# A change to a kernel

A Trainium2 kernel in Tile. Each change is traced through the code before it is run; then its result is given, and at the end why.

## The inputs

From the reference program:

~~~python
D_MODEL = 1024
BATCH = 1
SEQ = 512
DEPTH = 1
MEM_LEN = 256
MIX_WIDTH = D_MODEL
GDN_HEADS = 4
GDN_HEAD_DIM = 128
GDN_WIDTH = GDN_HEADS * GDN_HEAD_DIM
CFM_WIDTH = MIX_WIDTH - GDN_WIDTH
GDN_SHORT_CONV = 4
CHUNK = 64
CFM_KERNEL = 31
XATTN_HEADS = 4
XATTN_HEAD_DIM = D_MODEL // XATTN_HEADS
D_FF = 2816
FFN_CONV = 3
EPS = 1e-6
IN_COLS = 4 * GDN_WIDTH + 2 * GDN_HEADS + 2 * CFM_WIDTH
DEPTH_2 = 2
N_A_LAYERS = DEPTH_2 // 2
N_B_LAYERS = DEPTH_2 - N_A_LAYERS
RET_HEADS = 4
RET_QK_DIM = 256
RET_V_DIM = 512
RET_WIDTH = RET_HEADS * RET_V_DIM
RET_QK_WIDTH = RET_HEADS * RET_QK_DIM
RET_CHUNK = 128
ROPE_BASE = 10000.0
SB_HEADS = 8
SB_QK_DIM = 128
SB_V_DIM = 256
SB_QK_WIDTH = SB_HEADS * SB_QK_DIM
SB_WIDTH = SB_HEADS * SB_V_DIM
SB_BLOCK = 128
_drawn_inputs = setup_inputs
def setup_inputs(seed=0):
    out = dict(first_inputs(seed))
    for name, value in second_inputs(seed + 1).items():
        if name != "x":
            out[name + "_2"] = value
    return out
def setup_inputs(seed=0):
    import zlib
    import numpy as np
    out = dict(_drawn_inputs(seed))
    spreads = {}
    factors = {'cfm_ln_b': 3.114,
     'ffn_conv_b': 2.749,
     'ret_norm_post_2': 5.823,
     'kv_norm_2': 6.609,
     'sb_norm_pre_2': 6.175,
     'sb_norm_post_2': 6.991}
    for name, (base, spread) in spreads.items():
        noise = np.random.default_rng([zlib.crc32(name.encode()), seed]).standard_normal(out[name].shape)
        drawn = base * np.exp(spread * noise) if base else spread * noise
        out[name] = __import__('jax').numpy.asarray(drawn.astype(out[name].dtype))
    for name, factor in factors.items():
        out[name] = (out[name] * factor).astype(out[name].dtype)
    return out
~~~

## The kernel

This version passes the check below. Parts that the changes do not touch are left out, as marked.

~~~python
import math
from collections import deque
from contextlib import ExitStack
import numpy as np
import concourse.bass as bass
import concourse.tile as tile
from concourse import mybir
F32 = mybir.dt.float32
F32R = mybir.dt.float32r
I32 = mybir.dt.int32
AF = mybir.ActivationFunctionType
ALU = mybir.AluOpType
PSUM = bass.MemoryType.PSUM
P = 128
T = 512
NTB = 4
D = 1024
NKB = 8
EPS = 1e-6
MEM = 256
GH = 4
# ... lines 22 to 26 left out
for _n, _c in (("convw", 48), ("gnorm", 1), ("cfmw", 124), ("cfmb", 4), ("lng", 4), ("lnb", 4),
               ("fcw", 132), ("fcb", 44), ("kvn", 8), ("sbn", 8), ("alog", 4), ("dtb", 4),
               ("g0", 8), ("g2", 8), ("g4", 8), ("memg", 8), ("retg", 8)):
# ... lines 30 to 34 left out
for _n, _c in (("ident", 128), ("cum", 128), ("ones", 128), ("neg", 128), ("m1", 128), ("lvl", 6 * 64),
               ("sbn1", 128), ("sbb", 128)):
    _KCOLS[_n] = (_nk, _nk + _c)
    _nk += _c
NKC = _nk
def shape_constants():
    k = np.zeros((P, NKC), np.float32)
    i = np.arange(P)
    def put(n, a):
        k[:, _KCOLS[n][0]:_KCOLS[n][1]] = a
    put("ident", np.eye(P))
# ... lines 46 to 52 stand in the diff
        lv.append(((i[:, None] // s) % 2 == 1) & (i[:, None] // (2 * s) == m[None, :] // s))
    put("lvl", np.concatenate(lv, 1))
    put("sbn1", (i[None, :] >= i[:, None]))
    put("sbb", (i[None, :] < i[:, None]))
    half = 128
    inv = (np.float32(1.0) / (np.float32(10000.0) ** (np.arange(half, dtype=np.float32) / np.float32(half)))).astype(np.float32)
    ang = (np.arange(T, dtype=np.float32)[:, None] * inv[None, :]).astype(np.float32)
    rope = np.concatenate([np.cos(ang).T, np.sin(ang).T], 1).astype(np.float32)
    d = np.zeros((4, P, T), np.float32)
    tt = np.arange(T)
    for h in range(4):
        lg = math.log1p(-2.0 ** (-5 - h))
        diff = tt[None, :] - i[:, None]
        d[h] = np.where(diff >= 0, np.exp(lg * np.maximum(diff, 0)), 0.0) / 16.0
    return k, rope, d
def lay_a(w, starts):
    K = w.shape[0]
    return np.ascontiguousarray(np.stack(
        [w[:, s:s + P].reshape(K // P, P, P).transpose(1, 0, 2).reshape(P, K) for s in starts]))
def lay_b(w, order):
    return np.ascontiguousarray(np.stack(
        [w[kg * 256:kg * 256 + 256, c:c + 512].reshape(2, P, 512).transpose(1, 0, 2).reshape(P, 1024)
         for kg, c in order]))
def lay_all(inp):
    f = {n: np.asarray(a) for n, a in inp.items()}
    col = lambda v: v.reshape(-1, P).T
    w_in = f["w_in"][0]
# ... lines 80 to 85 left out
    cf = 2056
# ... lines 87 to 116 left out
    cols = {
# ... lines 118 to 128 left out
    o["kc"], o["rope"], o["rd"] = shape_constants()
    return {n: np.ascontiguousarray(a) for n, a in o.items()}
class Fill:
    def __init__(self):
        self.q = deque()
    def add(self, g):
        self.q.append(g)
    def take(self, us):
        while us > 0 and self.q:
            try:
                us -= next(self.q[0])
            except StopIteration:
                self.q.popleft()
    def drain(self):
        self.take(1e9)
def run(g):
    for _ in g:
        pass
def block_kernel(ctx, tc, i, out, upto=5):
    nc = tc.nc
    PE, ACT, DVE, GP = nc.tensor, nc.scalar, nc.vector, nc.gpsimd
    ctx.enter_context(tc.manual_schedule(engines={mybir.EngineType.PE}))
    const = ctx.enter_context(tc.tile_pool(name="const", bufs=1))
    wp = ctx.enter_context(tc.tile_pool(name="w", bufs=1))
    xp = ctx.enter_context(tc.tile_pool(name="x", bufs=1))
# ... lines 154 to 160 stand in the diff
        return U((P, n), F32R, name + "h"), U((P, n), F32R, name + "l")
    def H4(name):
        return up.tile([P, D], F32, tag="h", bufs=4, name=name)
    def ACC(name="acc"):
        return pp.tile([P, 512], F32, tag="acc", bufs=5, name=name)
# ... lines 166 to 178 stand in the diff
        return cols[:, a:b] if k is None else cols[:, a + k:a + k + 1]
    def K(n, a0=0, a1=None):
        a, b = _KCOLS[n]
        return kc[:, a + a0:(b if a1 is None else a + a1)]
    ident = K("ident")
    V = {}
    def f32(ap):
        return ap.bitcast(F32) if ap.dtype != F32 else ap
    def weight(src, name, view, scale=None):
        raw = wp.tile([P, 1024], F32, tag="raw", bufs=NRAW, name="raw_" + name)
        nc.sync.dma_start(raw, src)
        hi = wp.tile([P, 1024], F32R, tag="whi", bufs=NW, name="hi_" + name)
        lo = wp.tile([P, 1024], F32R, tag="wlo", bufs=NW, name="lo_" + name)
        if scale is None:
            ACT.copy(hi, raw)
            DVE.tensor_tensor(lo, raw, f32(hi), op=ALU.subtract)
        else:
            w = 1024 // len(scale)
            for k, s in enumerate(scale):
                q = slice(k * w, (k + 1) * w)
                ACT.activation(hi[:, q], raw[:, q], AF.Copy, scale=s)
                DVE.scalar_tensor_tensor(lo[:, q], raw[:, q], s, f32(hi[:, q]), op0=ALU.mult, op1=ALU.subtract)
        c = P if view == "a" else 512
        return (hi.rearrange("p (k c) -> p k c", c=c), lo.rearrange("p (k c) -> p k c", c=c))
    def split(src, hi, lo):
        ACT.copy(hi, src)
        DVE.tensor_tensor(lo, src, f32(hi), op=ALU.subtract)
    def mm3(ps, a, b, start, stop):
        PE.matmul(ps, a[0], b[0], start=start, stop=False)
        PE.matmul(ps, a[0], b[1], start=False, stop=False)
        PE.matmul(ps, a[1], b[0], start=False, stop=stop)
# ... lines 210 to 213 left out
    def dense_a(ps, w, x, cs=slice(None)):
        for k in range(NKB):
            mm3(ps[:, cs], kx(w, k), (x[0][:, k, cs], x[1][:, k, cs]), k == 0, k == NKB - 1)
            if k % 2:
                yield 1.3
    def dense_first(blocks, box, x):
        for hf in range(2):
            box["turn"](hf)
            for w, ps in blocks:
                run(dense_a(ps, w, x, slice(hf * 256, hf * 256 + 256)))
    def tokens_b(ps, wsrc, w0, nk, lhs, name, scale=None, kgs=None):
        for kg in (range(nk // 2) if kgs is None else kgs):
            w = weight(wsrc[w0 + kg], name, "b", None if scale is None else scale[2 * kg:2 * kg + 2])
            for tb in range(len(ps)):
                for k in range(2):
                    kk = 2 * kg + k
                    mm3(ps[tb], lhs(kk, tb), kx(w, k), kk == 0, kk == nk - 1)
                yield 1.3
    def xl(x):
        return lambda k, tb: (x[0][:, k, tb * P:(tb + 1) * P], x[1][:, k, tb * P:(tb + 1) * P])
    def rsqrt(x, n, a, b, name="rs", x1=None):
        v, hx, y, q = (col([P, n], name + "_" + c) for c in "vhyq")
# ... lines 236 to 242 stand in the diff
        for _ in range(3):
            if n == 1:
                DVE.tensor_scalar(q, y, y, hx, op0=ALU.mult, op1=ALU.mult)
            else:
                DVE.tensor_tensor(q, y, y, op=ALU.mult)
# ... lines 248 to 265 stand in the diff
            pt = AUX(name + "_pt").rearrange("p (k t) -> p k t", k=2)
            for q in range(2):
                for t in range(2):
                    PE.transpose(pt[:, q, t * P:(t + 1) * P],
                                 hs2[t][(kb + q) // 4][:, ((kb + q) % 4) * P:((kb + q) % 4 + 1) * P], ident)
            if gcol is None:
                d = (slice(None), slice(kb, kb + 2), slice(c0, c0 + 256))
                split(pt, x[0][d], x[1][d])
            else:
                for q in range(2):
                    d = (slice(None), kb + q, slice(c0, c0 + 256))
                    ACT.activation(x[0][d], pt[:, q, :], AF.Copy, scale=C(gcol, kb + q))
                    DVE.scalar_tensor_tensor(x[1][d], pt[:, q, :], C(gcol, kb + q), f32(x[0][d]),
                                             op0=ALU.mult, op1=ALU.subtract)
    def new_x(name, n=T):
        return (xp.tile([P, NKB, n], F32R, tag="xhi", name=name + "hi"),
                xp.tile([P, NKB, n], F32R, tag="xlo", name=name + "lo"))
    def gload(ap, name):
        g = [U(name=name + "a"), U(name=name + "b")]
        for k in range(2):
# ... lines 286 to 293 stand in the diff
            h = V["h"][tb]
            yg = []
            for k in range(2):
# ... lines 297 to 309 stand in the diff
        def turn(self, hf):
            if self.x is None:
                self.x = new_x(self.name)
            turn_pair([self.hs.pop(2 * hf), self.hs.pop(2 * hf + 1)], self.x, hf * 256, self.gcol, self.name)
    def first_blocks(bd, wsrc, names, scale=None):
        blocks = []
        bd.turn(0)
        for q, n in enumerate(names):
            blocks.append((weight(wsrc[q], n, "a", None if scale is None else scale[q]), ACC(n)))
            run(dense_a(blocks[-1][1], blocks[-1][0], bd.x, slice(0, 256)))
        bd.turn(1)
        for w, ps in blocks:
            run(dense_a(ps, w, bd.x, slice(256, 512)))
            yield ps
    def out_half_then_tok(wsrc, lhs, nk, bd, name, w0=0, ys=None, first=None):
        ps, g = first if first is not None else begin_half(wsrc, lhs, nk, name, w0)
        run(g)
        y0 = []
        for tb in range(NTB):
            if ys is None:
                y0.append(U(name=name + "ys"))
                ACT.copy(y0[tb], ps[tb])
            else:
                y0.append(ys[0][tb])
                DVE.tensor_tensor(y0[tb], y0[tb], ps[tb], op=ALU.add)
        ws = [weight(wsrc[w0 + nk // 2 + q], name + "v%d" % q, "b") for q in range(nk // 2)]
        for tb in range(NTB):
            p1 = ACC(name + "y1")
            for kk in range(nk):
                mm3(p1, lhs(kk, tb), kx(ws[kk // 2], kk % 2), kk == 0, kk == nk - 1)
            if ys is not None:
                DVE.tensor_tensor(ys[1][tb], ys[1][tb], p1, op=ALU.add)
                p1 = ys[1][tb]
            bd.post(tb, [y0[tb], p1])
    def begin_half(wsrc, lhs, nk, name, w0=0):
        ps = [ACC(name + "y0") for _ in range(NTB)]
# ... lines 346 to 374 stand in the diff
        pab = AUX("pab")
        for k in range(NKB):
# ... lines 377 to 384 stand in the diff
            pt = AUX("pabt", (P, 32))
            for c in range(4):
                PE.transpose(pt[:, c * 8:c * 8 + 8], sab[0:8, c * P:(c + 1) * P], ident[0:8, 0:8])
            ptv = pt.rearrange("p (c e) -> p c e", e=8)
            DVE.tensor_tensor(v16(AL), ptv[:, :, 0:4], bc4(C("dtb")), op=ALU.add)
            ACT.activation(v16(BE), ptv[:, :, 4:8], AF.Sigmoid)
            DVE.tensor_scalar(T0, AL, -1.0, None, op0=ALU.mult)
            DVE.tensor_tensor(T0, T0, AL, op=ALU.min)
            ACT.activation(T0, T0, AF.Exp)
            ea = col([P, 4], "ea")
            ACT.activation(ea, C("alog"), AF.Exp)
            DVE.tensor_scalar(T1, T0, 2.0, None, op0=ALU.add)
            DVE.reciprocal(T1, T1)
            DVE.tensor_tensor(T0, T0, T1, op=ALU.mult)
            DVE.tensor_tensor(T1, T0, T0, op=ALU.mult)
            DVE.tensor_scalar(T2, T1, 1.0 / 15, 1.0 / 13, op0=ALU.mult, op1=ALU.add)
            for n in (11, 9, 7, 5, 3, 1):
                DVE.tensor_tensor(T2, T2, T1, op=ALU.mult)
                DVE.tensor_scalar(T2, T2, 1.0 / n, None, op0=ALU.add)
            DVE.scalar_tensor_tensor(T2, T2, 2.0, T0, op0=ALU.mult, op1=ALU.mult)
            DVE.scalar_tensor_tensor(T2, AL, 0.0, T2, op0=ALU.max, op1=ALU.add)
            DVE.scalar_tensor_tensor(v16(G), v16(T2), -1.0, bc4(ea), op0=ALU.mult, op1=ALU.mult)
        def decay2():
            pg = AUX("pgc", (P, 32))
            PE.matmul(pg[:, 0:16], K("cum"), G, start=True, stop=True)
            PE.matmul(pg[:, 16:32], K("ones"), G, start=True, stop=True)
            DVE.tensor_copy(GC, pg[:, 0:16])
            DVE.tensor_tensor(KD, pg[:, 16:32], GC, op=ALU.subtract)
            ACT.activation(EGL, pg[:, 16:32], AF.Exp)
# ... lines 414 to 433 stand in the diff
            for d in range(1, 4):
                DVE.scalar_tensor_tensor(a[:, d:], ps[:, :T - d], C("convw", blk * 4 + 3 - d), a[:, d:],
# ... lines 436 to 466 stand in the diff
            return a[:, c * 4:c * 4 + 4].unsqueeze(2).broadcast_to((P, 4, n))
        def rows(src, c, name):
            pr = AUX(name)
# ... lines 470 to 507 stand in the diff
        half = lambda t, c: t[c // 2][:, (c % 2) * 512:(c % 2) * 512 + 512]
# ... lines 509 to 524 stand in the diff
            at = U(name="AT")
            DVE.tensor_tensor(at, pq, E[c], op=ALU.mult)
            AT[c], Um[c] = at, um
            F.take(2.5)
        for c in range(4):
            pm = AUX("mt")
            for hd in range(4):
                PE.transpose(hv(pm)[:, hd, :], hv(half(M, c))[:, hd, :], ident)
            ACT.copy(half(Ti, c), pm)
        for lv in range(6):
# ... lines 535 to 541 stand in the diff
                for q in range(2):
                    for hd in range(4):
                        PE.matmul(plv[:, q, hd, :], hv(Um[pr * 2 + q])[:, hd, :],
                                  even(hv(half(Ti, pr * 2 + q))[:, hd, :]), start=True, stop=True)
                xx = U(name="X")
# ... lines 547 to 553 stand in the diff
                for q in range(2):
                    for hd in range(4):
# ... lines 556 to 562 stand in the diff
                    PE.transpose(hv(pm)[:, hd, :], hv(half(Ti, c))[:, hd, :], ident)
                ACT.copy(half(M, c), pm)
        pre_ = {}
        def pre(c):
# ... lines 567 to 573 stand in the diff
            if c < 3:
                kd = U(name="kd")
                DVE.tensor_tensor(hv(kd), hv(pk), bch(KD, c), op=ALU.mult)
            pv = AUX("vt")
            for hd in range(4):
                PE.transpose(hv(pv)[:, hd, :], vh[hd][:, cs(c)], ident)
# ... lines 580 to 629 stand in the diff
                if c:
                    PE.matmul(hv(pvn)[:, hd, :], hv(wT)[:, hd, :], hv(S)[:, hd, :], start=False, stop=True)
            vn = U(name="vn")
            ACT.copy(vn, pvn)
            if pend:
                next(pend, None)
            F.take(1.5)
            if c < 3:
                pS = AUX("S")
                for hd in range(4):
                    PE.matmul(hv(pS)[:, hd, :], hv(kd)[:, hd, :], hv(vn)[:, hd, :], start=True, stop=True)
                Sn = U(name="S")
                if c:
                    DVE.tensor_tensor(hv(Sn), hv(S), bch(EGL, c), op=ALU.mult)
                    DVE.tensor_tensor(Sn, Sn, pS, op=ALU.add)
                else:
                    DVE.tensor_copy(Sn, pS)
            po = ACC("o")
            for hd in range(4):
                if c:
# ... lines 650 to 666 stand in the diff
                    PE.matmul(pc[:, c:c + 1], ca[b][:, c * P:(c + 1) * P], K("ones", 0, 1), start=b == 0, stop=b == 3)
            mu = col([P, 4], "lnmu")
            DVE.tensor_scalar(mu, pc, 1.0 / 512, None, op0=ALU.mult)
            yield 1
            pr = AUX("lnmr")
            for c in range(4):
                PE.transpose(pr[:, c * P:(c + 1) * P], mu[:, c:c + 1].broadcast_to((P, P)), ident)
            sqs = []
            for b in range(4):
                DVE.tensor_tensor(ca[b], ca[b], pr, op=ALU.subtract)
                sq = U(name="lnsq")
                ACT.activation(sq, ca[b], AF.Square)
                sqs.append(sq)
            yield 4
            pc = AUX("lnv", (P, 4))
            for c in range(4):
                for b in range(4):
                    PE.matmul(pc[:, c:c + 1], sqs[b][:, c * P:(c + 1) * P], K("ones", 0, 1), start=b == 0, stop=b == 3)
            r = rsqrt(pc, 4, 1.0 / 512, EPS, "ln")
            yield 3
            pr = AUX("lnr")
            for c in range(4):
                PE.transpose(pr[:, c * P:(c + 1) * P], r[:, c:c + 1].broadcast_to((P, P)), ident)
            for b in range(4):
                DVE.tensor_tensor(ca[b], ca[b], pr, op=ALU.mult)
                ACT.activation(ca[b], ca[b], AF.Silu, scale=C("lng", b), bias=C("lnb", b))
                o = UR("c")
# ... lines 694 to 727 stand in the diff
            ps = ACC("mk")
            for q in range(2):
                w = weight(i["xa_k"][b + q], "mk", "a")
                for us in dense_a(ps[:, q * MEM:(q + 1) * MEM], w, x):
                    yield us / 2
            split(ps, kh, kl)
            for q in range(2):
                kT.append((kh[:, q * MEM:(q + 1) * MEM], kl[:, q * MEM:(q + 1) * MEM]))
    def memory_v(x, v):
        for hf in range(2):
            ps = [ACC("mv") for _ in range(2)]
            yield from tokens_b(ps, i["xa_v"], hf * 4, 8, xl(x), "mv")
# ... lines 740 to 742 left out
    def stage2(bd, kT, v):
        q = {}
        oT = {}
# ... lines 746 to 748 left out
        def qblk(b):
            ps = ACC("xq")
            run(dense_a(ps, weight(i["xa_q"][b], "xq", "a"), bd.x))
# ... lines 752 to 783 left out
        def pv(hd):
            for e in range(2):
                po = AUX("xo")
# ... lines 787 to 792 left out
        for b, ps in enumerate(first_blocks(bd, i["xa_q"], ["xq"] * 4)):
# ... lines 794 to 809 left out
        F = Fill()
# ... lines 811 to 818 left out
    def stage3(bx, bd):
# ... lines 820 to 829 left out
        def glu(b, c0, c1):
            ACT.activation(c0, c0, AF.Silu)
            DVE.tensor_tensor(c0, c0, c1, op=ALU.mult)
            m[b] = UR("m")
            split(c0, *m[b])
# ... lines 835 to 842 left out
        for n, ps in enumerate(first_blocks(bx, i["f_up"], ["up"] * 4)):
# ... lines 844 to 862 left out
    def out_add(ys, wsrc, w0, lhs, bd, name, ws=None):
        if ws is None:
            ws = [weight(wsrc[w0 + q], name, "b") for q in range(4)]
        for tb in range(NTB):
# ... lines 867 to 881 left out
    def stage4(bx, bd):
# ... lines 883 to 897 left out
        def av(hd, v, sc, on):
            for tb in range(NTB):
                po = AUX("ro")
# ... lines 901 to 932 left out
        pend = None
        for hd in range(4):
# ... lines 935 to 942 left out
            else:
                o_, oT_ = on, []
                qk_heads(hd, lambda n: [turn(o_[k], oT_) for k in ((0, 1), (2, 3), (), ())[n]])
                pend = out_add(ys, i["r_out"], (hd - 1) * 4, lambda k, tb, oT_=oT_: kx(oT_[tb], k), None, "ro")
# ... lines 947 to 963 left out
            on = []
# ... lines 965 to 973 left out
            else:
# ... lines 975 to 977 left out
                oT = []
# ... lines 979 to 1010 left out
    def stage5(bx, bd):
# ... lines 1012 to 1017 left out
        pend = None
# ... lines 1019 to 1021 left out
        for p in range(4):
# ... lines 1023 to 1031 left out
            W, wts, sgs, oT = {}, {}, {}, []
# ... lines 1033 to 1062 left out
            def pv(hd):
                for e in range(2):
                    po = AUX("so")
# ... lines 1066 to 1084 left out
            for tb in range(NTB):
                v.append(UR("sv"))
# ... lines 1087 to 1096 left out
            pend = out_add(ys, i["s_out"], p * 4, lambda k, tb, oT=oT: cut(oT[k], tb * P, (tb + 1) * P),
                           bd if p == 3 else None, "so")
        run(pend)
    lhs, kT, v = stage1()
    b1 = Boundary(gload(i["norm_g"][1], "gp"), "g2", "x2", upto == 1)
    out_half_then_tok(i["w_out"], lhs, 8, b1, "wo")
    if upto < 2:
        return
    lhs, first = stage2(b1, kT, v)
    b2 = Boundary(gload(i["norm_g"][3], "gp"), "g4", "x3", upto == 2)
    out_half_then_tok(i["xa_o"], lhs, 8, b2, "xo", first=first)
    if upto < 3:
        return
    b3 = Boundary(gload(i["norm_g"][5], "gp"), "retg", "x4", upto == 3)
# ... lines 1111 to 1117 stand in the diff
    b5 = Boundary(gload(i["sb_post"][0], "gp"), None, "x6", True)
    stage5(b4, b5)
def kernel(**inputs):
    import concourse.bacc as _bacc
    from concourse.bass_utils import run_bass_kernel_spmd as _run
    nc = _bacc.Bacc("TRN2", target_bir_lowering=False, num_devices=1)
    arrays, args = {}, {}
    for name, a in lay_all(inputs).items():
        arrays[f"in_{name}_dram"] = a
        args[name] = nc.dram_tensor(f"in_{name}_dram", a.shape, mybir.dt.from_np(a.dtype), kind="ExternalInput").ap()
    out = nc.dram_tensor("out_0_dram", (T, D), F32, kind="ExternalOutput").ap()
# ... lines 1129 to 1131 left out
    return r.results[0]["out_0_dram"].reshape(1, T, D)
~~~

## The check

Each version is built for the chip and then run in the instruction-level simulator with its race detector on. The run must end, and the outputs must be finite and agree with the reference within bounds. A version can fail by a data race, a semaphore race, a deadlock, NaN or inf, wrong values, a read of memory that it has not written, or a refusal by the build. The simulator fills memory that was never written with NaN and refuses most reads of bytes that still belong to an earlier tile. Tile gives a tile its slot at its first write; tiles of one tag take their slots in the order in which the code first writes them, while other ready work may be reordered; a deadlock over slots is found when the kernel is built. The race detector takes semaphore waits and drains, with what follows from them, as order. Queue order serves between TensorE's matmuls and transposes, except in the row-tile case below; on another engine it does not order a compute instruction's write after an earlier compute instruction's read, whatever the distance. It also counts as data races, when nothing orders them, two engines on one PSUM bank and 32-partition quadrant, reads included; two matmuls from different row tiles of one tiling mode into one bank and quadrant; and two Pool instructions in which different Q7 cores both read or both write the same 16 partitions, the cores being counted from each operand's start partition. A wait on an engine's compute instruction covers its earlier compute instructions. Most reads of SBUF or PSUM bytes last written under another tensor's name are refused, padding included.

## Change 1, to the kernel above

~~~diff
--- before.py
+++ after.py
@@ -46,7 +46,7 @@
     put("cum", (i[:, None] <= i[None, :]))
     put("ones", 1.0)
     put("neg", np.where(i[None, :] >= i[:, None], 0.0, -1e30))
-    put("m1", (i[:, None] % 2 == 0) & (i[None, :] == i[:, None] + 1))
+    put("m1", -1.0 * ((i[:, None] % 2 == 0) & (i[None, :] == i[:, None] + 1)))
     m = np.arange(64)
     lv = []
     for s in (2, 4, 8, 16, 32, 64):
@@ -154,7 +154,8 @@
     up = ctx.enter_context(tc.tile_pool(name="u", bufs=1))
     sp = ctx.enter_context(tc.tile_pool(name="s", bufs=1))
     pp = ctx.enter_context(tc.tile_pool(name="ps", bufs=1, space=PSUM))
-    NU, NW, NRAW = 44, 6, 3
+    NU, NW, NRAW, FI = 44, 6, 3, 1
+    NC = {1: 40, 2: 16, 4: 16, 6: 4, 8: 8, 16: 4}
     def U(shape=(P, 512), dt=F32, name="u"):
         return up.tile(list(shape), dt, tag="u", bufs=NU, name=name)
     def UR(name, n=512):
@@ -166,13 +167,15 @@
     def AUX(name="aux", shape=(P, 512)):
         return pp.tile(list(shape), F32, tag="aux", bufs=3, name=name)
     def col(shape, name="c"):
-        return sp.tile(list(shape), F32, tag="c%d" % int(np.prod(shape[1:])), bufs=8, name=name)
+        return sp.tile(list(shape), F32, tag="c%d" % int(np.prod(shape[1:])), bufs=NC[int(np.prod(shape[1:]))], name=name)
     cols = const.tile([P, NCOL], F32, name="cols")
     kc = const.tile([P, NKC], F32, name="kc")
-    def load_h(eng):
+    eps = const.tile([P, 1], F32, name="eps")
+    GP.memset(eps, EPS)
+    def load_h(engs):
         h = [H4("h%d" % tb) for tb in range(NTB)]
         for tb in range(NTB):
-            eng.dma_start(h[tb], i["x"][tb * P:(tb + 1) * P, :])
+            engs[tb].dma_start(h[tb], i["x"][tb * P:(tb + 1) * P, :])
         return h
     def C(n, k=None):
         a, b = _COLS[n]
@@ -236,7 +239,10 @@
         if x1 is not None:
             DVE.tensor_tensor(q, x, x1, op=ALU.add)
             x = q
-        DVE.tensor_scalar(v, x, a, b, op0=ALU.mult, op1=ALU.add)
+        if isinstance(b, float):
+            DVE.tensor_scalar(v, x, a, b, op0=ALU.mult, op1=ALU.add)
+        else:
+            DVE.scalar_tensor_tensor(v, x, a, b, op0=ALU.mult, op1=ALU.add)
         DVE.tensor_scalar(hx, v, 0.5, None, op0=ALU.mult)
         DVE.tensor_scalar(y.bitcast(I32), v.bitcast(I32), 1, None, op0=ALU.logical_shift_right)
         DVE.tensor_scalar(y.bitcast(I32), y.bitcast(I32), -1, RSQRT_MAGIC_NEG, op0=ALU.mult, op1=ALU.add)
@@ -248,18 +254,32 @@
                 DVE.tensor_tensor(q, q, hx, op=ALU.mult)
             DVE.scalar_tensor_tensor(y, q, 1.5, y, op0=ALU.subtract, op1=ALU.mult)
         return y
+    def rsqrt_act(s, a, name):
+        y, m, q, r = (col([P, 1], name + "_" + c) for c in "ymqr")
+        ACT.activation(y, s, AF.Abs_reciprocal_sqrt, scale=a, bias=eps)
+        DVE.tensor_scalar(m, s, -0.5 * a, -0.5 * EPS, op0=ALU.mult, op1=ALU.add)
+        DVE.tensor_scalar(q, y, y, m, op0=ALU.mult, op1=ALU.mult)
+        DVE.scalar_tensor_tensor(r, q, 1.5, y, op0=ALU.add, op1=ALU.mult)
+        return r
     def halves(ap):
         return [ap[:, 0:512], ap[:, 512:1024]]
-    def sumsq_rsqrt(hv, name):
+    def sumsq_rsqrt(hv, name, act):
         s = [col([P, 1], name + "s%d" % k) for k in range(2)]
         for k in range(2):
             ACT.activation(U(name="junk"), hv[k], AF.Square, accum_out=s[k])
-        return rsqrt(s[0], 1, 1.0 / D, EPS, name, x1=s[1])
-    def normed(hv, name):
-        r = sumsq_rsqrt(hv, name)
+        if not act:
+            return rsqrt(s[0], 1, 1.0 / D, EPS, name, x1=s[1])
+        t = col([P, 1], name + "t")
+        DVE.tensor_tensor(t, s[0], s[1], op=ALU.add)
+        return rsqrt_act(t, 1.0 / D, name)
+    def normed(hv, name, act=True, eng=None):
+        r = sumsq_rsqrt(hv, name, act)
         hs = [U(name=name + "_hs") for _ in range(2)]
         for k in range(2):
-            ACT.activation(hs[k], hv[k], AF.Copy, scale=r)
+            if eng is None:
+                ACT.activation(hs[k], hv[k], AF.Copy, scale=r)
+            else:
+                eng.tensor_scalar(hs[k], hv[k], r, None, op0=ALU.mult)
         return hs
     def turn_pair(hs2, x, c0, gcol, name):
         for kb in range(0, NKB, 2):
@@ -286,8 +306,8 @@
             nc.sync.dma_start(g[k], ap[k * 512:(k + 1) * 512].partition_broadcast(P))
         return g
     class Boundary:
-        def __init__(self, g, gcol, name, last):
-            self.g, self.gcol, self.name, self.last = g, gcol, name, last
+        def __init__(self, g, gcol, name, last, act=True):
+            self.g, self.gcol, self.name, self.last, self.act = g, gcol, name, last, act
             self.hs = {}
             self.x = None
         def post(self, tb, y):
@@ -297,13 +317,13 @@
                 t = U(name="yg")
                 DVE.tensor_tensor(t, y[k], self.g[k], op=ALU.mult)
                 yg.append(t)
-            r = sumsq_rsqrt(y, self.name + "y")
+            r = sumsq_rsqrt(y, self.name + "y", self.act)
             for k, hh in enumerate(halves(h)):
                 DVE.scalar_tensor_tensor(hh, yg[k], r, hh, op0=ALU.mult, op1=ALU.add)
                 if self.last:
                     nc.sync.dma_start(out[tb * P:(tb + 1) * P, k * 512:(k + 1) * 512], hh)
             if not self.last:
-                self.hs[tb] = normed(halves(h), self.name)
+                self.hs[tb] = normed(halves(h), self.name, self.act)
         def __getitem__(self, k):
             assert k == "turn"
             return self.turn
@@ -346,29 +366,32 @@
         return ps, tokens_b(ps, wsrc, w0, nk, lhs, name + "w")
     def stage1():
         nc.sync.dma_start(kc[:, 0:P], i["kc"][:, 0:P])
-        V["h"] = load_h(nc.scalar)
-        nc.sync.dma_start(cols, i["cols"])
-        nc.sync.dma_start(kc[:, P:], i["kc"][:, P:])
+        nc.scalar.dma_start(cols, i["cols"])
+        V["h"] = load_h([nc.sync, nc.sync, nc.scalar, nc.scalar])
+        wab = U((P, 64), F32, "wab")
+        nc.scalar.dma_start(wab, i["w_ab"])
+        nc.scalar.dma_start(kc[:, P:], i["kc"][:, P:])
         bd = Boundary(None, "g0", "x1", False)
         for tb in range(NTB):
-            bd.hs[tb] = normed(halves(V["h"][tb]), "x1")
-        cf, ca = [], []
-        def glu(pa, pb):
-            b = len(cf)
+            bd.hs[tb] = normed(halves(V["h"][tb]), "x1", eng=DVE)
+        cf, ca = [None] * 4, [None] * 4
+        def glu(b, pa, pb):
             sg = U(name="cfs")
             ACT.activation(sg, pb, AF.Sigmoid)
             c = U(name="cfc")
             DVE.tensor_tensor(c, pa, sg, op=ALU.mult)
-            cf.append(c)
             a = U(name="cfacc")
             ACT.activation(a, c, AF.Identity, scale=C("cfmw", b * 31 + 30), bias=C("cfmb", b))
-            ca.append(a)
+            cf[b], ca[b] = c, a
         pss = list(first_blocks(bd, i["w_in"], ["cfa", "cfb"] * 2))
         x = bd.x
-        glu(pss[0], pss[1])
-        glu(pss[2], pss[3])
-        wab = U((P, 64), F32, "wab")
-        nc.sync.dma_start(wab, i["w_ab"])
+        glu(0, pss[0], pss[1])
+        glu(1, pss[2], pss[3])
+        def cfm_blk(b):
+            pa, pb = ACC("cfa"), ACC("cfb")
+            yield from dense_a(pa, weight(i["w_in"][2 * b], "cfa", "a"), x)
+            yield from dense_a(pb, weight(i["w_in"][2 * b + 1], "cfb", "a"), x)
+            glu(b, pa, pb)
         wh, wl = UR("wab", 64)
         split(wab, wh, wl)
         wv = [a.rearrange("p (k c) -> p k c", c=8) for a in (wh, wl)]
@@ -377,8 +400,8 @@
             mm3(pab[0:8, :], kx(wv, k), kx(x, k), k == 0, k == NKB - 1)
         sab = U(name="sab")
         ACT.copy(sab[0:8, :], pab[0:8, :])
-        gd = const.tile([P, 10, 16], F32, name="gd")
-        AL, BE, G, GC, BG, KD, EGL, T0, T1, T2 = (gd[:, k, :] for k in range(10))
+        gd = const.tile([P, 16, 16], F32, name="gd")
+        AL, BE, G, GC, BG, KD, EGL, T0, T1, T2, SSQ, QE, RK, LB, BR = (gd[:, k, :] for k in range(15))
         v16 = lambda a: a.rearrange("p (c h) -> p c h", h=4)
         bc4 = lambda a: a.unsqueeze(1).broadcast_to((P, 4, 4))
         def decay1():
@@ -414,20 +437,12 @@
             ACT.activation(KD, KD, AF.Exp)
             ACT.activation(BG, GC, AF.Exp)
             DVE.tensor_tensor(BG, BG, BE, op=ALU.mult)
-        wi = 4
-        for b in range(2):
-            pa, pb = ACC("cfa"), ACC("cfb")
-            run(dense_a(pa, weight(i["w_in"][wi], "cfa", "a"), x))
-            if b == 0:
-                decay1()
-            run(dense_a(pb, weight(i["w_in"][wi + 1], "cfb", "a"), x))
-            wi += 2
-            glu(pa, pb)
-            if b == 1:
-                decay2()
-        def conv4(e, hd, w):
+        wi = 8
+        raws = [[None] * GH for _ in range(3)]
+        qh, kh, vh = raws
+        def conv4(e, hd):
             ps = ACC("qkv")
-            yield from dense_a(ps, weight(i["w_in"][w], "qkv", "a"), x)
+            yield from dense_a(ps, weight(i["w_in"][wi + 3 * hd + e], "qkv", "a"), x)
             blk = e * 4 + hd
             a = U(name="qkva")
             ACT.activation(a, ps, AF.Copy, scale=C("convw", blk * 4 + 3))
@@ -436,31 +451,6 @@
                                          op0=ALU.mult, op1=ALU.add)
             ACT.activation(a, a, AF.Silu)
             raws[e][hd] = a
-        raws = [[None] * GH for _ in range(3)]
-        qh, kh, vh = raws
-        gate = [None] * GH
-        rl2 = {}
-        def l2a(hd):
-            pc = AUX("l2c", (P, 8))
-            for e in range(2):
-                sq = U(name="l2sq")
-                ACT.activation(sq, raws[e][hd], AF.Square)
-                for c in range(4):
-                    PE.matmul(pc[:, e * 4 + c:e * 4 + c + 1], sq[:, c * P:(c + 1) * P], K("ones", 0, 1), start=True, stop=True)
-            rl2[hd] = rsqrt(pc, 8, 1.0, EPS, "l2")
-        def l2b(hd):
-            for e in range(2):
-                pr = AUX("l2r")
-                for c in range(4):
-                    PE.transpose(pr[:, c * P:(c + 1) * P], rl2[hd][:, e * 4 + c:e * 4 + c + 1].broadcast_to((P, P)), ident)
-                DVE.scalar_tensor_tensor(raws[e][hd], raws[e][hd], (P ** -0.5) if e == 0 else 1.0, pr,
-                                         op0=ALU.mult, op1=ALU.mult)
-        def gate_blk(hd, w):
-            ps = ACC("gate")
-            yield from dense_a(ps, weight(i["w_in"][w], "gate", "a"), x)
-            a = U(name="gate")
-            ACT.activation(a, ps, AF.Silu)
-            gate[hd] = a
         def hv(t):
             return t.rearrange("p (h c) -> p h c", h=4)
         def bch(a, c, n=P):
@@ -470,38 +460,62 @@
             for hd in range(4):
                 PE.transpose(pr[:, hd * P:(hd + 1) * P], src[:, c * 4 + hd:c * 4 + hd + 1].broadcast_to((P, P)), ident)
             return pr
+        gate = []
+        def gate_blk(hd):
+            ps = ACC("gate")
+            yield from dense_a(ps, weight(i["w_in"][wi + 12 + hd], "gate", "a"), x)
+            if hd == 0:
+                gate.extend(U(name="gate") for _ in range(4))
+            for c in range(4):
+                ACT.activation(hv(gate[c])[:, hd, :], ps[:, c * P:(c + 1) * P], AF.Silu)
+        pss = ACC("l2c")
+        b4 = lambda a, n=4: a.unsqueeze(1).broadcast_to((P, n, a.shape[1]))
+        def l2a(hd):
+            for e in range(2):
+                sq = U(name="l2sq")
+                ACT.activation(sq, raws[e][hd], AF.Square)
+                for c in range(4):
+                    o = e * 16 + c * 4 + hd
+                    PE.matmul(pss[:, o:o + 1], sq[:, c * P:(c + 1) * P], K("ones", 0, 1), start=True, stop=True)
+        def l2b():
+            DVE.tensor_scalar(QE, pss[:, 0:16], EPS * P, EPS * EPS * P, op0=ALU.mult, op1=ALU.add)
+            DVE.tensor_copy(RK, rsqrt(pss[:, 16:32], 16, 1.0, EPS, "l2"))
+            ACT.activation(LB, RK, AF.Ln)
+            DVE.tensor_tensor(LB, LB, GC, op=ALU.subtract)
+            DVE.tensor_tensor(BR, BE, RK, op=ALU.mult)
+            DVE.tensor_tensor(BG, BG, RK, op=ALU.mult)
+            DVE.tensor_tensor(KD, KD, RK, op=ALU.mult)
         E = [None] * 4
         def decay_rows(c):
             pr = rows(GC, c, "gcr")
             e = U(name="E")
-            for hd in range(4):
-                DVE.scalar_tensor_tensor(hv(e)[:, hd, :], hv(pr)[:, hd, :], GC[:, c * 4 + hd:c * 4 + hd + 1], K("neg"),
-                                         op0=ALU.subtract, op1=ALU.add)
-            ACT.activation(e, e, AF.Exp)
+            DVE.tensor_tensor(hv(e), hv(pr), b4(K("neg")), op=ALU.add)
             E[c] = e
         for hd in range(GH):
             for e in range(2):
-                run(conv4(e, hd, wi + 3 * hd + e))
+                run(conv4(e, hd))
                 if hd and e == 0:
                     l2a(hd - 1)
-                if hd and e == 1:
-                    l2b(hd - 1)
+                if hd == 0 and e == 0:
+                    decay1()
+                if hd == 2 and e == 0:
+                    decay2()
         F = Fill()
         for hd in range(GH):
-            F.add(conv4(2, hd, wi + 3 * hd + 2))
+            F.add(conv4(2, hd))
+        for b in (2, 3):
+            F.add(cfm_blk(b))
         for hd in range(GH):
-            F.add(gate_blk(hd, wi + 12 + hd))
+            F.add(gate_blk(hd))
+        mem_hs = memory_rows()
+        decay_rows(0)
+        decay_rows(1)
         F.take(5)
         l2a(3)
+        l2b()
         F.take(1)
-        decay_rows(0)
-        decay_rows(1)
-        F.take(1)
-        l2b(3)
         decay_rows(2)
         decay_rows(3)
-        F.take(3)
-        b4 = lambda a, n=4: a.unsqueeze(1).broadcast_to((P, n, a.shape[1]))
         AT, Um = [None] * 4, [None] * 4
         Ti = [H4("Ti%d" % k) for k in range(2)]
         M = [H4("M%d" % k) for k in range(2)]
@@ -509,16 +523,19 @@
         def cs(c):
             return slice(c * P, (c + 1) * P)
         for c in range(4):
+            for hd in range(4):
+                ACT.activation(hv(E[c])[:, hd, :], hv(E[c])[:, hd, :], AF.Exp, bias=LB[:, c * 4 + hd:c * 4 + hd + 1])
             pk = AUX("kk")
             for hd in range(4):
                 PE.matmul(hv(pk)[:, hd, :], kh[hd][:, cs(c)], kh[hd][:, cs(c)], start=True, stop=True)
             um = U(name="U")
             DVE.tensor_tensor(um, pk, E[c], op=ALU.mult)
-            pb = rows(BE, c, "br")
+            F.take(1)
+            pb = rows(BR, c, "br")
             DVE.tensor_tensor(um, um, pb, op=ALU.mult)
             m = half(M, c)
             DVE.tensor_tensor(hv(m), hv(um), b4(K("m1")), op=ALU.mult)
-            DVE.scalar_tensor_tensor(hv(m), hv(m), -1.0, b4(ident), op0=ALU.mult, op1=ALU.add)
+            DVE.tensor_tensor(hv(m), hv(m), b4(ident), op=ALU.add)
             pq = AUX("qk")
             for hd in range(4):
                 PE.matmul(hv(pq)[:, hd, :], kh[hd][:, cs(c)], qh[hd][:, cs(c)], start=True, stop=True)
@@ -535,7 +552,7 @@
             s = 2 << lv
             even = lambda a: a.rearrange("p (b two s) -> p b two s", two=2, s=s)[:, :, 0, :]
             X = []
-            F.take(1)
+            F.take(FI)
             for pr in range(2):
                 pl = AUX("lt")
                 plv = pl.rearrange("p (c h m) -> p c h m", c=2, h=4)
@@ -547,7 +564,7 @@
                 DVE.tensor_tensor(xx.rearrange("p (h m) -> p h m", m=64), pl.rearrange("p (h m) -> p h m", m=64),
                                   b4(K("lvl", lv * 64, lv * 64 + 64), 8), op=ALU.mult)
                 X.append(xx.rearrange("p (c h m) -> p c h m", c=2, h=4))
-            F.take(1)
+            F.take(FI)
             for pr in range(2):
                 px = AUX("tx")
                 pxv = px.rearrange("p (c h m) -> p c h m", c=2, h=4)
@@ -556,7 +573,7 @@
                         PE.matmul(pxv[:, q, hd, :], hv(half(M, pr * 2 + q))[:, hd, :], X[pr][:, q, hd, :], start=True, stop=True)
                 te = Ti[pr].rearrange("p (hb two s) -> p hb two s", two=2, s=s)[:, :, 0, :]
                 DVE.tensor_tensor(te, te, px.rearrange("p (hb s) -> p hb s", s=s), op=ALU.subtract)
-            F.take(1)
+            F.take(FI)
             for c in range(4):
                 pm = AUX("mt")
                 for hd in range(4):
@@ -567,7 +584,7 @@
             pk = AUX("kt")
             for hd in range(4):
                 PE.transpose(hv(pk)[:, hd, :], kh[hd][:, cs(c)], ident)
-            kbg = kd = wT = None
+            kbg = kd = wT = qg = None
             if c:
                 kbg = U(name="kbg")
                 DVE.tensor_tensor(hv(kbg), hv(pk), bch(BG, c), op=ALU.mult)
@@ -580,50 +597,44 @@
             bv = U(name="bv")
             DVE.tensor_tensor(hv(bv), hv(pv), bch(BE, c), op=ALU.mult)
             if c:
+                pr = rows(GC, c, "gcr")
+                qg = U(name="qg")
+                ACT.activation(qg, pr, AF.Exp)
+                for hd in range(4):
+                    DVE.tensor_tensor(hv(qg)[:, hd, :], hv(qg)[:, hd, :], qh[hd][:, cs(c)], op=ALU.mult)
+                F.take(1.2)
                 pw = AUX("w")
-                F.take(1.2)
                 for hd in range(4):
                     PE.matmul(hv(pw)[:, hd, :], hv(kbg)[:, hd, :], hv(half(M, c))[:, hd, :], start=True, stop=True)
                 wT = U(name="wT")
                 ACT.activation(wT, pw, AF.Copy, scale=-1.0)
-            pr = rows(GC, c, "gcr")
-            qg = None
-            if c:
-                qg = U(name="qg")
-                ACT.activation(qg, pr, AF.Exp)
-                for hd in range(4):
-                    DVE.tensor_tensor(hv(qg)[:, hd, :], hv(qg)[:, hd, :], qh[hd][:, cs(c)], op=ALU.mult)
             pre_[c] = (kd, bv, wT, qg)
         oT = []
         def onorm(c, po):
             osb = U(name="osb")
-            for hd in range(4):
-                DVE.scalar_tensor_tensor(hv(osb)[:, hd, :], hv(po)[:, hd, :], C("gnorm"), gate[hd][:, cs(c)],
-                                         op0=ALU.mult, op1=ALU.mult)
+            ACT.activation(osb, po, AF.Copy, scale=C("gnorm"))
             sq = U(name="osq")
             ACT.activation(sq, po, AF.Square)
             yield
             pc = AUX("oc", (P, 4))
             for hd in range(4):
                 PE.matmul(pc[:, hd:hd + 1], hv(sq)[:, hd, :], K("ones", 0, 1), start=True, stop=True)
-            r = rsqrt(pc, 4, 1.0 / P, EPS, "on")
+            r = rsqrt(pc, 4, 1.0 / P, QE[:, c * 4:c * 4 + 4], "on")
             yield
             pr = AUX("or")
             for hd in range(4):
                 PE.transpose(hv(pr)[:, hd, :], r[:, hd:hd + 1].broadcast_to((P, P)), ident)
             DVE.tensor_tensor(osb, osb, pr, op=ALU.mult)
+            DVE.tensor_tensor(osb, osb, gate[c], op=ALU.mult)
             oh, ol = UR("o")
             split(osb, oh, ol)
             oT.append((hv(oh), hv(ol)))
-        S = None
+        S = Sn = None
         pend = None
-        for hd in range(0):
-            pass
         pre(0)
         pre(1)
         for c in range(4):
             kd, bv, wT, qg = pre_.pop(c)
-            F.take(1)
             pvn = AUX("vn")
             for hd in range(4):
                 PE.matmul(hv(pvn)[:, hd, :], hv(half(M, c))[:, hd, :], hv(bv)[:, hd, :], start=True, stop=(c == 0))
@@ -650,17 +661,21 @@
                     PE.matmul(hv(po)[:, hd, :], hv(S)[:, hd, :], hv(qg)[:, hd, :], start=True, stop=False)
                 PE.matmul(hv(po)[:, hd, :], hv(vn)[:, hd, :], hv(AT[c])[:, hd, :], start=(c == 0), stop=True)
             S = Sn
+            F.take(1.2)
+            if c == 2:
+                F.drain()
             if pend:
                 next(pend, None)
             pend = onorm(c, po)
             next(pend)
             if c < 2:
                 pre(c + 2)
-        def cfm_finish():
+        def taps(bs):
             for d in range(1, 31):
-                for b in range(4):
+                for b in bs:
                     DVE.scalar_tensor_tensor(ca[b][:, d:], cf[b][:, :T - d], C("cfmw", b * 31 + 30 - d), ca[b][:, d:],
                                              op0=ALU.mult, op1=ALU.add)
+        def cfm_finish():
             pc = AUX("lnm", (P, 4))
             for c in range(4):
                 for b in range(4):
@@ -694,34 +709,34 @@
                 split(ca[b], *o)
                 cT.append(o)
         cT = []
-        F.drain()
-        xm, kT, v = memory_x(), [], {}
+        xm, kT, v = new_x("xm", MEM), [], {}
+        turn_pair(mem_hs, xm, 0, "memg", "xm")
         F.add(memory_k(xm, kT))
         F.add(memory_v(xm, v))
         F.take(2.5)
         next(pend, None)
         F.take(3)
         next(pend, None)
-        F.take(20)
+        taps([0, 1])
+        taps([2, 3])
+        F.take(15)
         for us in cfm_finish():
             F.take(us)
         F.drain()
-        V["h"] = load_h(nc.sync)
+        V["h"] = load_h([nc.sync] * 4)
         def lhs(k, tb):
             if k < 4:
                 return kx(oT[tb], k)
             return cut(cT[k - 4], tb * P, (tb + 1) * P)
         return lhs, kT, v
-    def memory_x():
-        x = new_x("xm", MEM)
+    def memory_rows():
         hs = []
         for mb in range(2):
             m = [U(name="mema"), U(name="memb")]
             for k in range(2):
                 nc.sync.dma_start(m[k], i["mem"][mb * P:(mb + 1) * P, k * 512:(k + 1) * 512])
-            hs.append(normed(m, "xm"))
-        turn_pair(hs, x, 0, "memg", "xm")
-        return x
+            hs.append(normed(m, "xm", act=False))
+        return hs
     def memory_k(x, kT):
         for b in range(0, 8, 2):
             kh, kl = UR("mk")
@@ -1111,7 +1126,7 @@
     stage3(b2, b3)
     if upto < 4:
         return
-    b4 = Boundary(gload(i["ret_post"][0], "gp"), None, "x5", upto == 4)
+    b4 = Boundary(gload(i["ret_post"][0], "gp"), None, "x5", upto == 4, act=False)
     stage4(b3, b4)
     if upto < 5:
         return
~~~

### Trace

Step 1. Hunks in order.
- Constant `m1` changes sign.
- `FI = 1` is added, `NC` gives bufs per column tag, and there is a new const tile `eps`.
- `load_h` takes a list of engines.
- `rsqrt` accepts a tile as `b`; `rsqrt_act` is new; `sumsq_rsqrt` and `normed` get `act`/`eng`; `Boundary` gets `act`.
- Stage 1 start: DMA queues change, `wab` loads early, `glu(b, ...)` and `cfm_blk` are new, `gd` grows to 16 rows.
- cfm blocks 2 and 3 move into the fill queue.
- q/k normalisation is folded into `LB`, `BR`, `BG`, `KD`, `QE`; one ACC tile `pss` collects sums.
- Gates become four tiles indexed by token block `c`.
- `decay_rows` is reshaped and Exp moves to the c loop.
- `pre`, `onorm` and the main loop are reordered; `F.drain()` moves to `if c == 2`.
- `taps` is split out, `memory_rows` moves earlier, b4 gets `act=False`.

Step 2. Sign of `m1`. Before: m = um·m1·(-1) + ident. After: m1 is already negative, then `ident` is added. The two are equal.

Step 3. Is space still enough? Per partition: u 44×2048 = 90112; h 4×4096 = 16384; raw 3×4096 = 12288; whi and wlo 12×4096 = 49152; x 2×16384 = 32768. Sum 200704. kc is 1280 columns = 5120 B, cols 425 columns = 1700 B (1728 padded), gd 1024, eps 32. The column tags at 32 B slots: (40+16+16+4)×32 + 4×64 = 2688. Total 211296, against about 208 KiB. It fits on the printed tiles, by about 1,500 B; some declaration lines are left out.

Step 4. Algebra of the folding. `E = gcr_j + neg`, then Exp with bias `LB = ln(RK) - GC` gives rk_i·exp(gc_j - gc_i), with k row i normalised. The row side for U uses `BR = BE*RK`. `BG` and `KD` each take one RK, since `pk` holds raw k. q stays raw; the output norm then needs eps·P·(ssq + eps), and `QE` is ssq·EPS·P + EPS²·P. Column `o = e*16 + c*4 + hd` matches `QE[:, c*4:c*4+4]`. The values hold.

Step 5. `pss`: all 32 columns are written by `l2a(0..3)` before `l2b`; every matmul is single with `start=True`, so clearing the bank's bits loses nothing. It holds one of 5 ACC slots while one `qkv` at a time needs another. The name `pss` formerly held a list, but both `glu` calls precede the rebinding. `GC`, `BG`, `KD` come from `decay2` at hd == 2, before `l2b`. No gap there.

Step 6. `rsqrt` with n = 16: four tiles in the c16 tag with 4 bufs, called once. c4 has 16 bufs and c1 has 40. A STT with a [P,4] SBUF tile as second tensor and `pc` in PSUM has only one PSUM input. Legal. `eps` is written by a memset before its readers, and Tile orders it.

Step 7. The gates. Who writes `gate[c]` before `onorm` reads it? `gate_blk(hd)` writes only `hv(gate[c])[:, hd, :]`, so each gate tile is full only after all four gate blocks have run. The reader is `DVE.tensor_tensor(osb, osb, gate[c], op=ALU.mult)` over all 512 columns. The blocks run only as far as the `F.take` calls push them.

Step 8. Queue contents in chunks. `dense_a` yields 1.3 at k = 1, 3, 5, 7: four chunks per block. conv4(2, ·): 4 blocks, chunks 1–16. cfm_blk 2 and 3: two dense_a each, chunks 17–32. gate_blk 0: 33–36; 1: 37–40; 2: 41–44; 3: 45–48. A block's closing ACT instructions run only when the chunk after its fourth is requested (StopIteration costs nothing).

Step 9. Count of takes. `F.take(5)`: 5, 3.7, 2.4, 1.1, -0.2, four chunks. `F.take(1)`: one; total 5. In the c loop each trip has `F.take(1)` = 1 and `F.take(2.5)` = 2: 12, total 17. The level loop has three `F.take(FI)` with FI = 1, six trips: 18, total 35. `pre(0)` takes none; `pre(1)` has `F.take(1.2)` = 1: total 36.

Step 10. Main loop. c = 0: `F.take(1.5)` = 2 (38); `F.take(1.2)` = 1 (39); `pend` is None; `pend = onorm(0, po)`, one `next`; `pre(2)` one chunk (40). c = 1: after `vn`, `next(pend)` runs the `oc` part to the second yield; `F.take(1.5)` (42); `F.take(1.2)` (43); c is not 2, so no drain; the second `next(pend)` runs the last part of onorm(0), which reads `gate[0]`.

Step 11. State at 43 chunks: gate_blk(0) closed when chunk 37 was requested, gate_blk(1) when 41 was. gate_blk(2) is at its third chunk, and gate_blk(3) has not begun. Heads 0 and 1 of `gate[0]` are written, columns 256 to 511 are not. The Python list has four entries, so no indexing error appears. The read precedes the write in program order, so Tile can order it only as write-after-read and cannot supply the data.

Step 12. Did the earlier code have this gap? Its queue held 16 conv plus 16 gate chunks, 32, and its takes reached 35 by the end of the level loop. The 16 cfm chunks put ahead of the gates push the end to 48. The new drain falls one trip too late, since onorm(0) finishes in trip 1 and the drain comes in trip 2.

Step 13. What sits in those columns? Far more than 44 `u` tiles were written before `gate[0]` takes its slot, so the bytes last belonged to another tile. A read under the name `gate` is refused.

Step 14. Could slots deadlock first? Around `pre(2)`: raws 12, cf/ca 8, mem_hs 4, AT 3, gates 4, the c = 1 set 4, S 1, osb and sq 2, the pre(2) set 5: 43 of 44. At pre(3): 12+8+4+2+4, oT 2, S 1, osb/sq 2, c = 2 set 4, plus 4 = 43. Tight, but it fits.

Step 15. Remaining places. `cfm_blk` writes `cf[2..3]`, `ca[2..3]` at chunks before 33, ahead of `taps`. `mem_hs` is written before `turn_pair`. Both are in order. The Trainium skill does not say anything about `Abs_reciprocal_sqrt`; its Newton step matches the formula.

Step 16. Weighing. The half-written `gate[0]` read is certain on every schedule, since it is fixed by the traced order. Slot tightness is only a possibility. The forecast is a refused read of bytes `gate[0]` never received, at onorm(0)'s last multiply.

Verdict before the run: it reads memory that it has not written, or goes out of bounds (chance of passing: 4 in 100).

### Result

The version read memory that it had not written, or went out of bounds.

~~~text
RuntimeError: Attempt to read data for sbuf tensor gate_1904 (id: 224) accessed memory that's potentially conflicting with
  - X_1598 (line 160, 
~~~

## Trying a fix

Step 11 found it: gate_1904 is likely gate[0], and X_1598 (line 160) the earlier tile whose bytes its unwritten columns 256 to 511 still hold. The message is cut after line 160. The drain must precede the second next(pend) of trip 1.

~~~diff
--- before.py
+++ after.py
@@ -663,5 +663,5 @@
             S = Sn
             F.take(1.2)
-            if c == 2:
+            if c == 1:
                 F.drain()
             if pend:
~~~

The drain in trip 1 finishes gate_blk(2) and gate_blk(3), so all four heads of every gate tile are written before onorm(0) multiplies. The moved chunks take no new u slot, since the gate tiles already exist; they use one acc tile at a time beside po, within 5. The order of first u writes stays the same. A later fault hidden by the stopped run, in values or in the later stages, is the main remaining risk. Chance of passing: 88 in 100.

The patched version passed the check.

The run confirms that finishing the gates before trip 1's second `next(pend, None)` cures the fault; the patched version was not run on a chip. "The drain must precede" is too strong: the gate writes must, and larger earlier takes would also supply them. The patch gives up spreading the last five chunks over `pre(3)` and trip 2, where the takes now find an empty queue. No other printed place needs the same mend.

## Why change 1 failed

The check's own rule decides it: most reads of bytes that still belong to an earlier tile are refused, this multiply's among them. In straight code Tile by itself makes a read wait only for writes traced before it, and a queued generator's writes are traced when a take reaches them.

Before the change, the takes up to the end of the levels had already emptied the queue, so every gate was whole before the first `onorm`. By the code, a chip would multiply stale data into two heads (not run).

The trace in hindsight. Steps 9 to 11 decided it: 43 chunks, where full gates need all 48 and one request more, which closes the last block. Recounting confirms four chunks per `dense_a`, and step 12's 32-chunk older queue with 35 takes. The message bears out step 13: the bytes belonged to an older tile, not to untouched memory. Step 3 rested partly on left-out declarations. The patched version adds nothing to step 14's slot demand, because the chunks drained earlier write no new `u` tile, and its build finds no deadlock. The run shows nothing about `Abs_reciprocal_sqrt` on a chip.

To carry over. When a tile is filled piecewise by generators in a fill queue, and a change puts work ahead of them, takes less, moves a read or transposes the tile's indexing, count the chunks taken up to each read and compare with the request at which the last piece that it reads closes.
